# A change to a kernel

A Trainium2 kernel in Tile for eight cores. Each change is traced through the code before it is run; then its result is given, and at the end why.

## The inputs

From the reference program:

~~~python
D_MODEL = 4096
BATCH = 1
SEQ = 256
DEPTH = 2
HEAD_DIM = 128
GRID_W = 64
Q_BLOCK = 128
NORM_EPS = 1e-6
NEG_INF = -1e30
A_HEADS = 16
A_KV_HEADS = 4
ROPE_THETA = 10000.0
B_HEADS = 16
NA_ROWS_MAX = 8
NA_COLS = 16
C_HEADS = 32
C_KV_HEADS = 8
C_WINDOW = 128
A_Q = A_HEADS * HEAD_DIM
A_KV = A_KV_HEADS * HEAD_DIM
B_W = B_HEADS * HEAD_DIM
AB_WIDTH = A_Q + B_W
AB_IN = A_Q + 2 * A_KV + 3 * B_W + AB_WIDTH
C_Q = C_HEADS * HEAD_DIM
C_KV = C_KV_HEADS * HEAD_DIM
C_IN = C_Q + 2 * C_KV + C_Q
N_EVEN = (DEPTH + 1) // 2
N_ODD = DEPTH // 2
kernel_name = "hybrid_gqa_natten_swa_gated_encoder"
_drawn_inputs = setup_float32
def setup_float32(seed: int = 0) -> dict:
    key = jax.random.key(0)
    ks = jax.random.split(key, 12)
    f32 = jnp.float32
    x = jax.random.normal(ks[0], (BATCH, SEQ, D_MODEL), f32)
    norm_w = 1.0 + 0.02 * jax.random.normal(ks[1], (DEPTH, D_MODEL), f32)
    w_in_ab = jax.random.normal(ks[2], (N_EVEN, D_MODEL, AB_IN), f32) * D_MODEL ** -0.5
    w_out_ab = jax.random.normal(ks[3], (N_EVEN, AB_WIDTH, D_MODEL), f32) * AB_WIDTH ** -0.5
    q_norm_a = 1.0 + 0.02 * jax.random.normal(ks[4], (N_EVEN, HEAD_DIM), f32)
    k_norm_a = 1.0 + 0.02 * jax.random.normal(ks[5], (N_EVEN, HEAD_DIM), f32)
    rpb_b = 0.1 * jax.random.normal(ks[6], (N_EVEN, B_HEADS, 2 * NA_ROWS_MAX - 1, 2 * NA_COLS - 1), f32)
    w_in_c = jax.random.normal(ks[7], (N_ODD, D_MODEL, C_IN), f32) * D_MODEL ** -0.5
    w_out_c = jax.random.normal(ks[8], (N_ODD, C_Q, D_MODEL), f32) * C_Q ** -0.5
    sink_c = 0.5 * jax.random.normal(ks[9], (N_ODD, C_HEADS), f32)
    final_norm_w = 1.0 + 0.02 * jax.random.normal(ks[10], (D_MODEL,), f32)
    return {"x": x, "norm_w": norm_w, "w_in_ab": w_in_ab, "w_out_ab": w_out_ab,
            "q_norm_a": q_norm_a, "k_norm_a": k_norm_a, "rpb_b": rpb_b,
            "w_in_c": w_in_c, "w_out_c": w_out_c, "sink_c": sink_c,
            "final_norm_w": final_norm_w}
def setup_float32(seed=0):
    import zlib
    import numpy as np
    out = dict(_drawn_inputs(seed))
    spreads = {}
    factors = {'norm_w': 8.0,
     'q_norm_a': 8.0,
     'k_norm_a': 8.0,
     'rpb_b': 7.11,
     'sink_c': 5.417,
     'final_norm_w': 2.852}
    for name, (base, spread) in spreads.items():
        noise = np.random.default_rng([zlib.crc32(name.encode()), seed]).standard_normal(out[name].shape)
        drawn = base * np.exp(spread * noise) if base else spread * noise
        out[name] = __import__('jax').numpy.asarray(drawn.astype(out[name].dtype))
    for name, factor in factors.items():
        out[name] = (out[name] * factor).astype(out[name].dtype)
    return out
def setup_inputs():
    return {k: jnp.asarray(v).astype(jnp.bfloat16) for k, v in setup_float32(0).items()}
~~~

## The kernel

This version passes the check below. Parts that the changes do not touch are left out, as marked.

~~~python
import math
import numpy as np
import ml_dtypes
from concourse import mybir, bass
F32 = mybir.dt.float32
BF = mybir.dt.bfloat16
I32 = mybir.dt.int32
F16 = mybir.dt.float16
FR = mybir.dt.float32r
S16 = 1.0 / 16
ACT = mybir.ActivationFunctionType
OP = mybir.AluOpType
AX = mybir.AxisListType
D = 4096
# ... lines 15 to 27 left out
def _tables():
# ... lines 29 to 35 left out
    ident = np.eye(128, dtype=np.float32)
# ... lines 37 to 43 left out
    kc = np.arange(64)
    nmask = np.where((kc[None, :] >= cs[:, None]) & (kc[None, :] < cs[:, None] + 16), 0.0, NEG).astype(np.float32)
    negd = np.zeros((128, 2, 256), np.float32)
# ... lines 47 to 52 left out
def kernel(tc, ins, outs):
# ... lines 54 to 59 left out
    pid = nc.partition_id()
# ... lines 61 to 63 left out
    w_c = ins["w_in_c"][0]
    wo_ab = ins["w_out_ab"][0]
    wo_c = ins["w_out_c"][0]
    out = outs[0]
    with tc.sbuf_pool(name="cst", bufs=1) as cst, tc.sbuf_pool(name="wp", bufs=7) as wp, \
# ... lines 69 to 72 left out
        ident = ident_t[:]
# ... lines 74 to 76 left out
        rev, negd = cb[:, 0:128], cb[:, 128:640]
        nwr2 = cst.tile([6, 128], BF, name="nwr2")
        cf = cst.tile([128, 192], F32, name="cf")
        nmask = cf[:, 128:192]
        ident_ft = cst.tile([128, 128], F32, name="ident_ft")
        ident_f = ident_ft[:]
        ones_bf = cst.tile([128, 128], BF, name="ones_bf")
        nc.vector.memset(ones_bf[:], 1.0)
        ident_h = cst.tile([128, 128], F16, name="ident_h")
        nc.vector.tensor_copy(ident_h[:], ident)
        nc.gpsimd.tensor_copy(ident_f, ident)
        ones_h = cst.tile([128, 1], F16, name="ones_h")
# ... lines 89 to 95 left out
        def pst(shape, dt, tag, nm):
            return ps.tile(shape, dt, name=nm, tag=tag)
        def rsqrt_small(dst, ssum, n, scl):
            v = wk.tile([128, n], F32, name="nr_v", tag="nr_v%d" % n)
            nc.vector.tensor_scalar(out=v[:], in0=ssum, scalar1=scl, scalar2=EPS, op0=OP.mult, op1=OP.add)
            ib = wk.tile([128, n], I32, name="nr_i", tag="nr_i%d" % n)
            nc.vector.tensor_scalar(out=ib[:], in0=v[:].bitcast(I32), scalar1=1, scalar2=None, op0=OP.logical_shift_right)
            y = wk.tile([128, n], F32, name="nr_y", tag="nr_y%d" % n)
            nc.vector.tensor_scalar(out=y[:].bitcast(I32), in0=ib[:], scalar1=-1.0, scalar2=float(0x5F3759DF), op0=OP.mult, op1=OP.add)
            t = wk.tile([128, n], F32, name="nr_t", tag="nr_t%d" % n)
            for it in range(3):
                nc.vector.tensor_tensor(out=t[:], in0=y[:], in1=y[:], op=OP.mult)
                nc.vector.scalar_tensor_tensor(out=t[:], in0=t[:], scalar=-0.5, in1=v[:], op0=OP.mult, op1=OP.mult)
                nc.vector.scalar_tensor_tensor(out=(dst if it == 2 else y[:]), in0=t[:], scalar=1.5, in1=y[:], op0=OP.add, op1=OP.mult)
        def bcast_cols(col, dst, nm):
            pb = pst([128, 256], F32, "att", "pb_" + nm)
            for tb in range(2):
                dg = wk.tile([128, 128], F32, name="dg", tag="th")
                nc.vector.tensor_scalar(out=dg[:], in0=ident_f, scalar1=col[:, tb:tb + 1], scalar2=None, op0=OP.mult)
                nc.tensor.matmul(pb[:, tb * 128:(tb + 1) * 128], lhsT=ones_f[:], rhs=dg[:], start=True, stop=True)
# ... lines 116 to 122 stand in the diff
                hs_.append(t)
                for k in range(0, 16, step):
# ... lines 125 to 146 stand in the diff
                def gather(dst, src, sem, cc=cc):
                    inc = cc.remote_dma_broadcast_einops(dst, src, remote_sem=sem, repeat=AG)
                    cc.wait_inc(sem, inc, acquire=[dst])
# ... lines 150 to 159 stand in the diff
                        nc.sync.dma_start(out=hv[nm, c // 4][:, c % 4 * 4:c % 4 * 4 + 4, :],
                                          in_=w_ab[c * 512:(c + 1) * 512, bass.ds(pid * 256 + oB + 2048 * i, 256)].rearrange("(t p) f -> p t f", p=128))
                wvb = lambda k, c0, n=128: hv["vb", k // 16][:, k % 16, c0:c0 + n]
                wqb = lambda: None
                wkb = lambda: None
                wqb.chunk = lambda c: hv["qb", c // 4][:, c % 4 * 4:c % 4 * 4 + 4, :]
                wkb.chunk = lambda c: hv["kb", c // 4][:, c % 4 * 4:c % 4 * 4 + 4, :]
                wrq, wrk = [], []
                nc.sync.dma_start(out=cf[:], in_=c_f32[:, :])
                nc.sync.dma_start(out=cb[:], in_=c_bf[:, 128:768])
                nc.sync.dma_start(out=nwr2[0:4, :], in_=ins["norm_w"][1, bass.ds(pid * 512, 512)].rearrange("(t p) -> t p", p=128))
                nc.sync.dma_start(out=nwr2[4:5, :], in_=ins["q_norm_a"][:, :])
                nc.sync.dma_start(out=nwr2[5:6, :], in_=ins["k_norm_a"][:, :])
                rp = cst.tile([128, 2, 2, 256], BF, name="rp", tag="S2a")
                rtab = ins["rpb_b"][0]
                def load_rp(r):
                    for h in range(2):
                        src = bass.AP(tensor=rtab.tensor, offset=rtab.offset + h * 465 + (7 - r) * 31 + 15 - 63,
                                      ap=[[1, 64], [31, 4], [1, 64]])
                        nc.sync.dma_start(
                            out=rp[(r % 2) * 64:(r % 2) * 64 + 64, h, r // 2, :].rearrange("p (a b) -> p a b", a=4), in_=src)
                wkv_t = big.tile([128, 32, 128], BF, name="wkv", tag="K")
                for k in range(0, 32, 8):
                    nc.sync.dma_start(out=wkv_t[:, k:k + 8, :], in_=w_ab[k * 128:(k + 8) * 128, bass.ds(pid * 128 + 2048, 128)].rearrange("(t p) f -> p t f", p=128))
                    load_rp(k // 8)
                wkv = lambda k, c0, n=128: wkv_t[:, k, c0:c0 + n]
                wqa = wblock("qa", w_ab, bass.ds(pid * 256, 256))
                oG = 2048 + 1024 + 6144
                xs = cst.tile([128, 2, 512], BF, name="xs", tag="S2b")
                nc.sync.dma_start(out=xs[:], in_=x[:, bass.ds(pid * 512, 512)].rearrange("(b p) f -> p b f", p=128))
                slp = cst.tile([128, 4], F32, name="slp")
                nc.sync.dma_start(out=slp[:], in_=c_sl[bass.ds(pid, 1), :, :].rearrange("a p f -> (a p) f"))
                snk_b = cst.tile([128, 4], BF, name="snk_b")
                nc.sync.dma_start(out=snk_b[:], in_=ins["sink_c"][0:1, :].to_broadcast([128, 4]))
                fwb = cst.tile([128, 512], BF, name="fwb")
                nc.sync.dma_start(out=fwb[:], in_=ins["final_norm_w"][None, :].to_broadcast([128, 512]))
                wgB = wblock("gB", w_ab, bass.ds(pid * 256 + oG + 2048, 256))
                wgA = wblock("gA", w_ab, bass.ds(pid * 256 + oG, 256))
                wo1 = {}
# ... lines 199 to 241 stand in the diff
                            eng.tensor_copy(t_[:, i:i + 2, :], wsrc.chunk(c)[:, i:i + 2, :])
                        dst.append(t_)
# ... lines 244 to 263 stand in the diff
                rsqrt_small(rs1[:], tot[:], 2, 1.0 / D)
                rb1 = cst.tile([128, 256], F32, name="rb1")
                bcast_cols(rs1, rb1[:], "x")
                rb1g = cst.tile([128, 256], F32, name="rb1g")
                nc.vector.tensor_scalar(out=rb1g[:], in0=rb1[:], scalar1=16.0, scalar2=None, op0=OP.mult)
                rs1g = cst.tile([128, 2], F32, name="rs1g")
                nc.vector.tensor_scalar(out=rs1g[:], in0=rs1[:], scalar1=16.0, scalar2=None, op0=OP.mult)
                rb1x2 = rb1[:].unsqueeze(1).to_broadcast([128, 2, 256])
                btab = cst.tile([128, 2, 2, 256], F32, name="btab", tag="S4")
                for h in range(2):
                    pbt = pst([128, 2, 256], F32, "att", "pbt")
                    for qb in range(2):
                        nc.tensor.matmul(pbt[:, qb, :], lhsT=rev, rhs=rp[:, h, qb, :], start=True, stop=True)
                    for qb in range(2):
                        nc.vector.scalar_tensor_tensor(out=btab[:, h, qb, :].rearrange("p (a b) -> p a b", a=4), in0=pbt[:, qb, :].rearrange("p (a b) -> p a b", a=4), scalar=1.0 / SCALE, in1=nmask.unsqueeze(1).to_broadcast([128, 4, 64]), op0=OP.mult, op1=OP.add)
                qbT = cst.tile([128, 2, 256], F32, name="qbT", tag="S1a")
                kbT = cst.tile([128, 2, 256], F32, name="kbT", tag="S1b")
                vb = cst.tile([128, 2, 256], F16, name="vb")
                nc.vector.tensor_tensor(out=qbT[:], in0=acc_q[:], in1=rb1x2, op=OP.mult)
                nc.vector.tensor_tensor(out=kbT[:], in0=acc_k[:], in1=rb1x2, op=OP.mult)
                for tb in range(2):
                    nc.scalar.activation(out=vb[:, tb, :], in_=acc_v[:, tb, :], func=ACT.Copy, scale=rs1g[:, tb:tb + 1])
                def unit(w, c0, rhs_of, ks, nm, accs=None, start=True, stop=True):
                    a = accs if accs is not None else pst([128, 256], F32, "acc", nm)
                    for i, k in enumerate(ks):
                        nc.tensor.matmul(a[:], lhsT=w(k, c0), rhs=rhs_of(k),
                                         start=start and i == 0, stop=stop and i == len(ks) - 1)
                    return a
                xk = lambda k: xT[:, k, :]
                def scores(qT, kT, nm):
                    s = pst([128, 2, 256], F32, "att", "s_" + nm)
                    for qb in range(2):
                        nc.tensor.matmul(s[:, qb, :], lhsT=qT[:, qb * 128:(qb + 1) * 128], rhs=kT, start=True, stop=True)
                    return s
                def softmax_tab(s, tab, sink=None):
                    sp = wk.tile([128, 2, 256], F32, name="sp", tag="sp")
                    m = wk.tile([128, 2], F32, name="m", tag="m")
                    for qb in range(2):
                        nc.vector.tensor_tensor_reduce(out=sp[:, qb, :], in0=s[:, qb, :], in1=tab[:, qb, :], scale=SCALE,
# ... lines 303 to 305 left out
                    nc.vector.tensor_scalar(out=nb[:], in0=m[:], scalar1=-1.0, scalar2=None, op0=OP.mult)
                    return exp_norm(sp, nb, None, sink)
                def exp_norm(sp, nb, sc, sink=None):
                    p = wk.tile([128, 2, 256], F16, name="p", tag="p")
                    sm = wk.tile([128, 2], F32, name="sm", tag="sm")
                    for qb in range(2):
                        nc.scalar.activation(out=p[:, qb, :], in_=sp[:, qb, :], func=ACT.Exp, bias=nb[:, qb:qb + 1],
                                             scale=(1.0 if sc is None else sc[:, qb:qb + 1]), accum_out=sm[:, qb:qb + 1])
                    if sink is not None:
                        es = wk.tile([128, 2], F32, name="es", tag="es")
                        nc.scalar.activation(out=es[:], in_=nb[:], func=ACT.Exp, bias=sink, scale=1.0)
                        nc.vector.tensor_tensor(out=sm[:], in0=sm[:], in1=es[:], op=OP.add)
                    ri = wk.tile([128, 2], F32, name="ri", tag="ri")
                    nc.vector.reciprocal(ri[:], sm[:])
                    for qb in range(2):
                        nc.vector.tensor_scalar(out=p[:, qb, :], in0=p[:, qb, :], scalar1=ri[:, qb:qb + 1], scalar2=None, op0=OP.mult)
                    return p
                def pvt_(p, nm):
                    pt = pst([128, 2, 256], F16, "att", "pt_" + nm)
# ... lines 325 to 327 left out
                    pts = wk.tile([128, 2, 256], F16, name="pts", tag="pts")
                    nc.vector.tensor_copy(pts[:], pt[:])
                    return pts
                def pvo(pts, vsl, nm):
                    o = pst([128, 256], F32, "att", "o_" + nm)
                    for kb in range(2):
                        nc.tensor.matmul(o[:], lhsT=vsl(kb), rhs=pts[:, kb, :], start=kb == 0, stop=kb == 1)
                    os_ = wk.tile([128, 256], F32, name="os", tag="os", bufs=3)
                    nc.scalar.copy(os_[:], o[:])
                    return os_
                def gated(a, rb, o, ydst):
                    g = wk.tile([128, 256], F32, name="g", tag="g")
                    nc.vector.tensor_tensor(out=g[:], in0=a[:], in1=rb, op=OP.mult)
                    th = wk.tile([128, 256], F32, name="th", tag="th")
# ... lines 342 to 359 stand in the diff
                sB = [scores(qbT[:, h, :], kbT[:, h, :], "B%d" % h) for h in range(2)]
                pB = [softmax_tab(sB[h], btab[:, h]) for h in range(2)]
                ptB, oBt = {}, {}
                def after_q(i):
                    if i == 5:
                        ptB[0] = pvt_(pB[0], "B0")
                    elif i == 6:
                        ptB[1] = pvt_(pB[1], "B1")
# ... lines 368 to 385 stand in the diff
                vpid = nc.vector.partition_id()
                nc.vector.tensor_copy(kz[:], ev_kv[:, bass.ds(vpid // 2, 1), :].rearrange("p a f -> p (a f)"))
                nc.vector.tensor_copy(vz[:], ev_kv[:, bass.ds(vpid // 2 + 4, 1), :].rearrange("p a f -> p (a f)"))
                for b in range(4):
                    nc.gpsimd.tensor_copy(ks_[b * 32:b * 32 + 32, :], kz[(b ^ 1) * 32:(b ^ 1) * 32 + 32, :])
                sqq = cst.tile([128, 3, 256], F16, name="sqq")
                nc.scalar.activation(out=sqq[:, 2, :], in_=kz[:], func=ACT.Square, scale=S16)
                qz = cst.tile([128, 2, 256], F32, name="qz")
                qs_ = cst.tile([128, 2, 256], F32, name="qs_", tag="S1a")
                for h in range(2):
                    nc.vector.tensor_tensor(out=qz[:, h, :], in0=a_q[h][:], in1=rb1[:], op=OP.mult)
                nc.scalar.activation(out=sqq[:, 0:2, :], in_=qz[:], func=ACT.Square, scale=S16)
                for b in range(4):
                    eng = nc.gpsimd.tensor_copy if b % 2 else nc.scalar.copy
                    eng(qs_[b * 32:b * 32 + 32, :, :], qz[(b ^ 1) * 32:(b ^ 1) * 32 + 32, :, :])
                a_g = {}
                def unit_h(w, c0, nm, mids):
                    a = pst([128, 256], F32, "acc", nm)
                    for q in range(4):
                        for f in mids.get(q, ()):
                            f()
                        unit(w, c0, xk, range(q * 8, q * 8 + 8), nm, accs=a, start=q == 0, stop=q == 3)
# ... lines 408 to 411 left out
                va = cst.tile([128, 2, 128], F16, name="va")
                qr = cst.tile([128, 2, 256], F32, name="qr")
                kr = cst.tile([128, 256], F32, name="kr")
                def v_tok():
                    pvt = pst([128, 2, 128], F16, "att", "pvt")
                    for tb in range(2):
                        nc.tensor.transpose(pvt[:, tb, :], vz[:, tb * 128:(tb + 1) * 128], ident_h[:])
                    nc.scalar.copy(va[:], pvt[:])
                def head_ms():
                    pss = pst([128, 3, 2], F32, "att", "pss")
                    for i in range(3):
                        for tb in range(2):
# ... lines 424 to 426 left out
                def rope():
# ... lines 428 to 431 left out
                    nc.vector.tensor_tensor(out=t4[:], in0=ks_[:], in1=sw[:, 1, :], op=OP.mult)
                    nc.vector.tensor_tensor(out=t3[:], in0=t3[:], in1=t4[:], op=OP.add)
                    nc.vector.tensor_tensor(out=kr[:], in0=t3[:], in1=rkb[:], op=OP.mult)
                    t1 = wk.tile([128, 2, 256], F32, name="t1", tag="sp")
                    t2 = wk.tile([128, 2, 256], F32, name="t2", tag="sp")
                    nc.vector.tensor_tensor(out=t1[:], in0=qz[:], in1=cw[:, 0:1, :].to_broadcast([128, 2, 256]), op=OP.mult)
                    nc.vector.tensor_tensor(out=t2[:], in0=qs_[:], in1=sw[:, 0:1, :].to_broadcast([128, 2, 256]), op=OP.mult)
                    nc.vector.tensor_tensor(out=qr[:], in0=t1[:], in1=t2[:], op=OP.add)
                a_g["B0"] = unit_h(wgB, 0, "a_gB0", {1: [v_tok], 2: [head_ms]})
            y1 = big.tile([128, 2, 8, 512], F16, name="y1", tag="B")
            yB, yA = y1[:, 0], y1[:, 1]
            with tc.collective(replica_groups=GROUP, shared_outs=[y1[:]], sems=2) as cc:
                s_yB, s_yA = cc.sems
                ysB = cst.tile([128, 2, 256], F16, name="ysB")
# ... lines 446 to 448 left out
                gather(yB, ysB[:].rearrange("p a f -> p (a f)"), s_yB, cc)
                sA = [scores(qr[:, h, :], kr[:], "A%d" % h) for h in range(2)]
                pA = []
                for h in range(2):
                    m = wk.tile([128, 2], F32, name="m", tag="m")
                    nc.vector.tensor_reduce(out=m[:], in_=sA[h][:], axis=AX.X, op=OP.max)
                    nb = wk.tile([128, 2], F32, name="nb", tag="nb")
                    nc.vector.scalar_tensor_tensor(out=nb[:], in0=m[:], scalar=-1.0, in1=scq[:, h * 2:h * 2 + 2], op0=OP.mult, op1=OP.mult)
                    pA.append(exp_norm(sA[h], nb, scq[:, h * 2:h * 2 + 2]))
                x0T = cst.tile([128, 4, 256], BF, name="x0T")
                def resid():
                    px0 = pst([128, 4, 256], BF, "att", "px0")
                    for u in range(4):
                        for tb in range(2):
                            nc.tensor.transpose(px0[:, u, tb * 128:(tb + 1) * 128], xs[:, tb, u * 128:(u + 1) * 128], ident)
                    nc.scalar.copy(x0T[:], px0[:])
                ptA, oAt = {}, {}
                vA = lambda kb: va[:, kb, :]
                def ptA_(h):
                    ptA[h] = pvt_(pA[h], "A%d" % h)
                def oA_(h):
# ... lines 470 to 479 stand in the diff
                s_h0, s_h1, s_h2, s_h3, s_ss = cc.sems
                yk = lambda k: y1[:, 1 - k // 16, k % 16 // 2, (k % 2) * 256:(k % 2) * 256 + 256]
                a_o = [unit(wo1f, u * 128, yk, range(16, 32), "a_o%d" % u, stop=False) for u in range(4)]
                x1T = cst.tile([128, 4, 256], F32, name="x1T", tag="S4")
                hs = cst.tile([128, 4, 256], F16, name="hs", tag="S2a")
                sq1 = cst.tile([128, 4, 256], BF, name="sq1", tag="S2b")
                pss2 = None
                for u in range(4):
                    unit(wo1f, u * 128, yk, range(16), "x", accs=a_o[u], start=False)
                    nc.vector.scalar_tensor_tensor(out=x1T[:, u, :], in0=a_o[u][:], scalar=16.0, in1=x0T[:, u, :], op0=OP.mult, op1=OP.add)
                    nc.vector.tensor_scalar(out=hs[:, u, :], in0=x1T[:, u, :], scalar1=nwc[:, 32 + u:33 + u], scalar2=S16, op0=OP.mult, op1=OP.mult)
                    nc.scalar.activation(out=sq1[:, u, :], in_=x1T[:, u, :], func=ACT.Square)
                    if u == 0:
                        gather(hg[:, 0], hs[:, 0, :], s_h0, cc)
                    elif u == 1:
                        gather(hg[:, 1], hs[:, 1, :], s_h1, cc)
                    elif u == 3:
                        gather(hg[:, 2], hs[:, 2, :], s_h2, cc)
                        gather(hg[:, 3], hs[:, 3, :], s_h3, cc)
                def hk(r, u):
                    return hg[:, u, r, :]
                b_kv = pst([128, 2, 256], F32, "acc", "b_kv")
                b_q = [pst([128, 2, 256], F32, "acc", "b_q%d" % i) for i in range(2)]
                def kvpart(r, u, first, last):
                    k = 4 * r + u
                    nc.tensor.matmul(b_kv[:, 0, :], lhsT=wkc(k, 0), rhs=hk(r, u), start=first, stop=last, skip_group_check=True)
                    for tb in range(2):
                        nc.tensor.matmul(b_kv[:, 1, tb * 128:(tb + 1) * 128], lhsT=hk(r, u)[:, tb * 128:(tb + 1) * 128], rhs=wkc(k, 128),
                                         start=False, stop=last, skip_group_check=True)
                def qpart(r, u, i, first, last):
                    k = 4 * r + u
# ... lines 511 to 550 stand in the diff
                nc.vector.tensor_tensor(out=kc[:], in0=b_kv[:, 0, :], in1=rb2[:], op=OP.mult)
# ... lines 552 to 559 stand in the diff
                s_y = cc.sems
# ... lines 561 to 567 stand in the diff
                def pt_(h, p):
                    return lambda: ptC.__setitem__(h, pvt_(p, "C%d" % h))
                def o_(h):
                    return lambda: oC.__setitem__(h, pvo(ptC[h], vs, "C%d" % h))
                def gates(i, mids):
                    a = pst([128, 256], F32, "acc", "b_g%d" % i)
                    for q in range(4):
                        for f in mids.get(q, ()):
# ... lines 576 to 586 stand in the diff
                gated(g0, rb2[:], oC[0], ys2[:, 0, :])
                gated(g1, rb2[:], oC[1], ys2[:, 1, :])
                gather(y2[0], ys2[:, 0:2, :].rearrange("p a f -> p (a f)"), s_y[0], cc)
                p2, p3 = smx(sC[2], 2), smx(sC[3], 3)
                g2 = gates(2, {3: [pt_(2, p2)]})
                g3 = gates(3, {0: [pt_(3, p3)], 1: [o_(2)], 2: [o_(3)]})
                gated(g2, rb2[:], oC[2], ys2[:, 2, :])
                gated(g3, rb2[:], oC[3], ys2[:, 3, :])
                gather(y2[1], ys2[:, 2:4, :].rearrange("p a f -> p (a f)"), s_y[1], cc)
            fint = big.tile([128, 2, 8, 257], F32, name="fint", tag="A")
            fin = [fint[:, i] for i in range(2)]
            with tc.collective(replica_groups=GROUP, shared_outs=[fint[:]], sems=2) as cc:
                s_f = cc.sems
                po = [pst([128, 512], F32, "acc", "po%d" % tb) for tb in range(2)]
                def outp(half, tb):
                    for r in range(8):
                        for j in range(2):
                            nc.tensor.matmul(po[tb][:], lhsT=y2[half][:, r, j * 256 + tb * 128:j * 256 + tb * 128 + 128], rhs=w2[half * 2 + j][:, r, :],
                                             start=half == 0 and r == 0 and j == 0, stop=half == 1 and r == 7 and j == 1)
                outp(0, 0)
                outp(0, 1)
                for tb in range(2):
                    outp(1, tb)
                    x2 = wk.tile([128, 512], F32, name="x2", tag="sp")
                    nc.vector.scalar_tensor_tensor(out=x2[:], in0=po[tb][:], scalar=16.0, in1=x1n[:, tb, :], op0=OP.mult, op1=OP.add)
                    fs = wk.tile([128, 257], F32, name="fs", tag="g")
                    junk = wk.tile([128, 512], BF, name="junk", tag="th")
                    nc.scalar.activation(out=junk[:], in_=x2[:], func=ACT.Square, accum_out=fs[:, 256:257])
                    nc.vector.tensor_tensor(out=fs[:, 0:256].bitcast(BF), in0=x2[:], in1=fwb[:], op=OP.mult)
                    gather(fin[tb], fs[:], s_f[tb], cc)
                for tb in range(2):
                    tf = wk.tile([128, 1], F32, name="tf", tag="tf")
                    nc.vector.tensor_reduce(out=tf[:], in_=fin[tb][:, :, 256:257].rearrange("p r a -> p (r a)"), axis=AX.X, op=OP.add)
                    rt = wk.tile([128, 1], F32, name="rt", tag="rt")
                    nc.scalar.activation(out=rt[:], in_=tf[:], func=ACT.Sqrt, scale=1.0 / D, bias=eps_t[:])
                    rf = wk.tile([128, 1], F32, name="rf", tag="rf")
                    nc.vector.reciprocal(rf[:], rt[:])
                    ob = wp.tile([128, 8, 512], BF, name="ob", tag="w")
# ... lines 625 to 627 left out
~~~

## The check

Each version is built for the chip and then run in the instruction-level simulator with its race detector on. The run must end, and the outputs must be finite and agree with the reference within bounds. A version can fail by a data race, a semaphore race, a deadlock, NaN or inf, wrong values, a read of memory that it has not written, or a refusal by the build. The simulator fills memory that was never written with NaN and refuses most reads of bytes that still belong to an earlier tile. Tile gives a tile its slot at its first write; tiles of one tag take their slots in the order in which the code first writes them, while other ready work may be reordered; a deadlock over slots is found when the kernel is built.

## Change 1, to the kernel above

~~~diff
--- before.py
+++ after.py
@@ -116,7 +116,7 @@
             nc.vector.tensor_copy(dst, pb[:])
         def wtile(nm):
             return wp.tile([128, 16, 256], BF, name="w_" + nm, tag="w")
-        def wblock(nm, src, col, step=8):
+        def wblock(nm, src, col, step=4):
             hs_ = []
             for half in range(2):
                 t = wtile(nm)
@@ -125,22 +125,24 @@
                     lo = (half * 16 + k) * 128
                     nc.sync.dma_start(out=t[:, k:k + step, :], in_=src[lo:lo + step * 128, col].rearrange("(t p) f -> p t f", p=128))
             return lambda k, c0, n=128, nk=None: (hs_[k // 16][:, k % 16, c0:c0 + n] if nk is None else hs_[k // 16][:, k % 16:k % 16 + nk, c0:c0 + n])
-        def wblock_u(nm, src, cols):
+        def wblock_u(nm, src, half, cols, step=4):
             sv = src.rearrange("(r u p) f -> p r u f", r=8, u=4)
-            hs_ = []
-            for half in range(2):
-                t = wp.tile([128, 2, 8, 256], BF, name="w_" + nm, tag="w")
-                hs_.append(t)
-                for u in range(2):
-                    off = 0
-                    for col, n in cols:
-                        nc.sync.dma_start(out=t[:, u, :, off:off + n], in_=sv[:, :, half * 2 + u, col])
-                        off += n
-            return lambda k, c0, n=128: hs_[(k % 4) // 2][:, k % 2, k // 4, c0:c0 + n]
+            t = wp.tile([128, 2, 8, 256], BF, name="w_" + nm, tag="w")
+            for u in range(2):
+                off = 0
+                for col, n in cols:
+                    for r in range(0, 8, step):
+                        nc.sync.dma_start(out=t[:, u, r:r + step, off:off + n], in_=sv[:, r:r + step, half * 2 + u, col])
+                    off += n
+            return t
         xT = big.tile([128, 32, 256], F16, name="xT", tag="A")
         xTr = big.tile([128, 32, 256], FR, name="xTr", tag="B")
         ev_kv = big.tile([128, 8, 256], F32, name="ev_kv")
         AG = "R p f -> S p R f"
+        ysA = cst.tile([128, 2, 256], F16, name="ysA")
+        held = cst.tile([1, 8], F16, name="held")
+        def hold(src):
+            nc.sync.dma_start(out=held[:], in_=src)
         with tc.manual_schedule(engines={PE, PEng}):
             with tc.collective(replica_groups=GROUP, shared_outs=[ev_kv[:]], sems=1) as cc:
                 s_kv, = cc.sems
@@ -150,10 +152,15 @@
                 oB = 2048 + 1024
                 xn = []
                 hv = {}
-                for c in range(8):
+                def load_x(c):
                     xc = wk.tile([128, 2, 512], BF, name="xc", tag="xc", bufs=4)
                     xn.append(xc)
                     nc.sync.dma_start(out=xc[:], in_=x[:, c * 512:(c + 1) * 512].rearrange("(b p) f -> p b f", p=128))
+                load_x(0)
+                load_x(1)
+                for c in range(8):
+                    if c > 1:
+                        load_x(c)
                     for i, nm in ((2, "vb"), (0, "qb"), (1, "kb")):
                         if c % 4 == 0:
                             hv[nm, c // 4] = wtile(nm)
@@ -199,43 +206,36 @@
                 for q in (2, 3, 0, 1):
                     t_ = wp.tile([128, 8, 512], BF, name="w_o1", tag="w")
                     wo1[q] = t_
-                    for k in range(0, 8, 4):
+                    for k in range(0, 8, 2):
                         lo = (q * 8 + k) * 128
-                        nc.sync.dma_start(out=t_[:, k:k + 4, :], in_=wo_ab[lo:lo + 512, :].rearrange("(t p) f -> p t f", p=128))
+                        nc.sync.dma_start(out=t_[:, k:k + 2, :], in_=wo_ab[lo:lo + 256, :].rearrange("(t p) f -> p t f", p=128))
                 wo1f = lambda k, c0, n=128: wo1[k // 8][:, k % 8, c0:c0 + n]
-                wkc = wblock_u("kc", w_c, [(bass.ds(pid * 128 + 4096, 128), 128), (bass.ds(pid * 128 + 5120, 128), 128)])
-                wq = [wblock_u("q%d" % i, w_c, [(bass.ds(pid * 512 + 256 * i, 256), 256)]) for i in range(2)]
-                wg = [wblock_u("g%d" % i, w_c, [(bass.ds(pid * 512 + 6144 + 256 * i, 256), 256)]) for i in range(2)]
-                woc = wo_c.rearrange("(r j p) f -> p r j f", r=8, j=4)
-                w2 = []
-                for j in range(4):
-                    t_ = wp.tile([128, 8, 512], BF, name="w_o2", tag="w")
-                    w2.append(t_)
-                    for r in range(0, 8, 4):
-                        nc.sync.dma_start(out=t_[:, r:r + 4, :], in_=woc[:, r:r + 4, j, :])
                 nwc = cst.tile([128, 38], F32, name="nwc")
                 pw = pst([128, 128], F32, "att", "pw")
-                for i in range(28):
+                for i in range(22):
                     nc.tensor.matmul(pw[:], lhsT=ones_bf[:], rhs=ones_bf[:], start=True, stop=True)
                 def nw_cols(src, n, off):
                     pnw = pst([128, n], BF, "att", "pnw")
                     nc.tensor.transpose(pnw[:], src[:], ident_t[0:n, 0:n])
                     nc.vector.tensor_copy(nwc[:, off:off + n], pnw[:])
                 nw_cols(nwr, 32, 0)
+                nwS = cst.tile([128, 32], F32, name="nwS")
+                nc.vector.tensor_scalar(out=nwS[:], in0=nwc[:, 0:32], scalar1=S16, scalar2=None, op0=OP.mult)
                 ssx = cst.tile([128, 2, 8], F32, name="ssx")
                 acc_q = pst([128, 2, 256], F32, "acc", "acc_q")
                 acc_k = pst([128, 2, 256], F32, "acc", "acc_k")
                 acc_v = pst([128, 2, 256], F32, "acc", "acc_v")
                 def xpose(c):
-                    px = pst([128, 4, 256], BF, "att", "px")
-                    for k in range(4):
-                        for tb in range(2):
-                            nc.tensor.transpose(px[:, k, tb * 128:(tb + 1) * 128], xn[c][:, tb, k * 128:(k + 1) * 128], ident)
                     for i in range(0, 4, 2):
+                        px = pst([128, 2, 256], BF, "att", "px")
+                        for k in range(2):
+                            for tb in range(2):
+                                nc.tensor.transpose(px[:, k, tb * 128:(tb + 1) * 128], xn[c][:, tb, (i + k) * 128:(i + k + 1) * 128], ident)
                         k0 = c * 4 + i
-                        nc.vector.tensor_tensor(out=xTr[:, k0:k0 + 2, :], in0=px[:, i:i + 2, :],
+                        for k in range(2):
+                            nc.scalar.activation(out=xT[:, k0 + k, :], in_=px[:, k, :], func=ACT.Copy, scale=nwS[:, k0 + k:k0 + k + 1])
+                        nc.vector.tensor_tensor(out=xTr[:, k0:k0 + 2, :], in0=px[:],
                                                 in1=nwc[:, k0:k0 + 2].unsqueeze(2).to_broadcast([128, 2, 256]), op=OP.mult)
-                        nc.scalar.activation(out=xT[:, k0:k0 + 2, :], in_=xTr[:, k0:k0 + 2, :].bitcast(F32), func=ACT.Copy, scale=S16)
                     for eng, wsrc, dst in ((nc.gpsimd, wqb, wrq), (nc.vector, wkb, wrk)):
                         t_ = wk.tile([128, 4, 256], FR, name="wr", tag="wr", bufs=4)
                         for i in range(0, 4, 2):
@@ -244,20 +244,32 @@
                     for tb in range(2):
                         junk = wk.tile([128, 512], BF, name="junk", tag="th")
                         nc.scalar.activation(out=junk[:], in_=xn[c][:, tb, :], func=ACT.Square, accum_out=ssx[:, tb, c:c + 1])
-                def proj1(c):
+                def proj1v(c):
                     for k in range(c * 4, c * 4 + 4):
                         for u in range(2):
                             nc.tensor.matmul(acc_v[:, u, :], lhsT=xT[:, k, u * 128:(u + 1) * 128], rhs=wvb(k, 0, 256), start=k == 0 and u == 0, stop=k == 31, skip_group_check=True)
+                def proj1(c):
                     for k in range(c * 4, c * 4 + 4):
                         for acc, w_ in ((acc_q, wrq), (acc_k, wrk)):
                             for u in range(2):
                                 nc.tensor.matmul(acc[:, u, :], lhsT=w_[c][:, k % 4, u * 128:(u + 1) * 128], rhs=xTr[:, k, :], start=k == 0 and u == 0, stop=k == 31, skip_group_check=True)
                 xpose(0)
                 for c in range(8):
+                    proj1v(c)
                     if c < 7:
                         xpose(c + 1)
                     proj1(c)
                 nw_cols(nwr2, 6, 32)
+                cw = cst.tile([128, 2, 256], F32, name="cw", tag="S2c")
+                sw = cst.tile([128, 2, 256], F32, name="sw")
+                nsw = cst.tile([128, 2], F32, name="nsw")
+                for b in range(4):
+                    nc.gpsimd.tensor_copy(nsw[b * 32:b * 32 + 32, :], nwc[(b ^ 1) * 32:(b ^ 1) * 32 + 32, 36:38])
+                for i in range(2):
+                    for o, col, dst in ((0, nwc[:, 36 + i:37 + i], cw), (64, nsw[:, i:i + 1], sw)):
+                        for lo, src in ((0, cf[0:64, o:o + 4].unsqueeze(2)), (64, cf[64:128, o:o + 64].unsqueeze(1))):
+                            nc.scalar.activation(out=dst[lo:lo + 64, i, :].rearrange("p (a b) -> p a b", a=4), in_=src.to_broadcast([64, 4, 64]),
+                                                 func=ACT.Copy, scale=col[lo:lo + 64, :])
                 rs1 = cst.tile([128, 2], F32, name="rs1")
                 tot = cst.tile([128, 2], F32, name="tot")
                 nc.vector.tensor_reduce(out=tot[:], in_=ssx[:], axis=AX.X, op=OP.add)
@@ -342,18 +354,18 @@
                     nc.scalar.activation(out=th[:], in_=g[:], func=ACT.Tanh, scale=0.5)
                     nc.vector.scalar_tensor_tensor(out=g[:], in0=th[:], scalar=1.0, in1=g[:], op0=OP.add, op1=OP.mult)
                     nc.vector.scalar_tensor_tensor(out=ydst, in0=g[:], scalar=0.5 * S16, in1=o[:], op0=OP.mult, op1=OP.mult)
-                def unit_r(src_of, chunk, ncol, nm, after=lambda i: None):
+                def unit_r(src_of, chunk, ncol, nm, eng, after=lambda i: None):
                     accs = [pst([128, 256], F32, "acc", nm + str(u)) for u in range(ncol // 128)]
                     for i in range(32 // chunk):
                         t_ = wk.tile([128, chunk, ncol], FR, name="wr2", tag="wr", bufs=4)
-                        (nc.gpsimd if i % 2 else nc.vector).tensor_copy(t_[:], src_of(i))
+                        eng(i)(t_[:], src_of(i))
                         for k in range(chunk):
                             for u in range(ncol // 128):
                                 nc.tensor.matmul(accs[u][:], lhsT=t_[:, k, u * 128:(u + 1) * 128], rhs=xTr[:, i * chunk + k, :],
                                                  start=i == 0 and k == 0, stop=i == 32 // chunk - 1 and k == chunk - 1)
                         after(i)
                     return accs
-                a_kv, = unit_r(lambda i: wkv_t[:, i * 8:i * 8 + 8, :], 8, 128, "a_kv")
+                a_kv, = unit_r(lambda i: wkv_t[:, i * 8:i * 8 + 8, :], 8, 128, "a_kv", lambda i: (nc.gpsimd.tensor_copy, nc.scalar.copy)[i % 2])
                 kvs = cst.tile([128, 256], F32, name="kvs")
                 nc.vector.tensor_tensor(out=kvs[:], in0=a_kv[:], in1=rb1[:], op=OP.mult)
                 gather(ev_kv[:], kvs[:], s_kv)
@@ -368,18 +380,7 @@
                     elif i == 7:
                         for h in range(2):
                             oBt[h] = pvo(ptB[h], lambda kb, h=h: vb[:, kb, h * 128:(h + 1) * 128], "B%d" % h)
-                a_q = unit_r(lambda i: wqa(i * 4, 0, 256, 4), 4, 256, "a_q", after_q)
-                cw = cst.tile([128, 2, 256], F32, name="cw", tag="S2c")
-                sw = cst.tile([128, 2, 256], F32, name="sw")
-                nsw = cst.tile([128, 2], F32, name="nsw")
-                for b in range(4):
-                    nc.gpsimd.tensor_copy(nsw[b * 32:b * 32 + 32, :], nwc[(b ^ 1) * 32:(b ^ 1) * 32 + 32, 36:38])
-                for i in range(2):
-                    for o, col, dst in ((0, nwc[:, 36 + i:37 + i], cw), (64, nsw[:, i:i + 1], sw)):
-                        nc.gpsimd.tensor_scalar(out=dst[0:64, i, :].rearrange("p (a b) -> p a b", a=4), in0=cf[0:64, o:o + 4].unsqueeze(2).to_broadcast([64, 4, 64]),
-                                                scalar1=col[0:64, :], scalar2=None, op0=OP.mult)
-                        nc.gpsimd.tensor_scalar(out=dst[64:128, i, :].rearrange("p (a b) -> p a b", a=4), in0=cf[64:128, o:o + 64].unsqueeze(1).to_broadcast([64, 4, 64]),
-                                                scalar1=col[64:128, :], scalar2=None, op0=OP.mult)
+                a_q = unit_r(lambda i: wqa(i * 4, 0, 256, 4), 4, 256, "a_q", lambda i: (nc.vector.tensor_copy, nc.gpsimd.tensor_copy)[i % 2], after_q)
                 kz = cst.tile([128, 256], F32, name="kz")
                 ks_ = cst.tile([128, 256], F32, name="ks_", tag="S1b")
                 vz = cst.tile([128, 256], F16, name="vz")
@@ -470,10 +471,27 @@
                     oAt[h] = pvo(ptA[h], vA, "A%d" % h)
                 a_g["A0"] = unit_h(wgA, 0, "a_gA0", {1: [resid], 3: [lambda: ptA_(0)]})
                 a_g["A1"] = unit_h(wgA, 128, "a_gA1", {0: [lambda: ptA_(1)], 1: [lambda: oA_(0)], 2: [lambda: oA_(1)]})
-                ysA = cst.tile([128, 2, 256], F16, name="ysA")
                 for h in range(2):
                     gated(a_g["A%d" % h], rb1g[:], oAt[h], ysA[:, h, :])
                 gather(yA, ysA[:].rearrange("p a f -> p (a f)"), s_yA, cc)
+                hold(ysA[0:1, 1, 0:8])
+                cols_c = [[(bass.ds(pid * 128 + 4096, 128), 128), (bass.ds(pid * 128 + 5120, 128), 128)]]
+                cols_c += [[(bass.ds(pid * 512 + 256 * i, 256), 256)] for i in range(2)]
+                wc_h = [[], [], []]
+                for half in range(2):
+                    for b in range(3):
+                        wc_h[b].append(wblock_u("c%d" % b, w_c, half, cols_c[b], step=8 if b == 0 else 4))
+                def halves(hs_):
+                    return lambda k, c0, n=128: hs_[(k % 4) // 2][:, k % 2, k // 4, c0:c0 + n]
+                wkc, wq = halves(wc_h[0]), [halves(wc_h[1]), halves(wc_h[2])]
+                wg = [halves([wblock_u("g%d" % i, w_c, half, [(bass.ds(pid * 512 + 6144 + 256 * i, 256), 256)]) for half in range(2)]) for i in range(2)]
+                woc = wo_c.rearrange("(r j p) f -> p r j f", r=8, j=4)
+                w2 = []
+                for j in range(4):
+                    t_ = wp.tile([128, 8, 512], BF, name="w_o2", tag="w")
+                    w2.append(t_)
+                    for r in range(0, 8, 2):
+                        nc.sync.dma_start(out=t_[:, r:r + 2, :], in_=woc[:, r:r + 2, j, :])
             hg = big.tile([128, 4, 8, 256], F16, name="hg", tag="A")
             ssg = big.tile([128, 8, 2], F32, name="ssg")
             with tc.collective(replica_groups=GROUP, shared_outs=[hg[:], ssg[:]], sems=5) as cc:
@@ -511,40 +529,47 @@
                     for j in range(2):
                         nc.tensor.matmul(b_q[i][:, j, :], lhsT=wq[i](k, j * 128), rhs=hk(r, u),
                                          start=first and j == 0, stop=last, skip_group_check=True)
-                for us in ((0,), (1,), (2, 3)):
-                    ks = [(r, u) for u in us for r in range(8)]
-                    for (r, u) in ks:
-                        kvpart(r, u, (r, u) == (0, 0), (r, u) == (7, 3))
+                def kv_all(us):
+                    for u in us:
+                        for r in range(8):
+                            kvpart(r, u, (r, u) == (0, 0), (r, u) == (7, 3))
+                def q_all(i, us, rs=range(8)):
+                    for u in us:
+                        for r in rs:
+                            qpart(r, u, i, (r, u) == (0, 0), (r, u) == (7, 3))
+                kv_all((0,))
+                for i in range(2):
+                    q_all(i, (0,))
+                pss2 = pst([128, 2], F32, "att", "pss2")
+                for tb in range(2):
+                    for u in range(4):
+                        nc.tensor.matmul(pss2[:, tb:tb + 1], lhsT=sq1[:, u, tb * 128:(tb + 1) * 128], rhs=ones_bf[:, 0:1], start=u == 0, stop=u == 3)
+                sss = cst.tile([128, 2], F32, name="sss")
+                nc.vector.tensor_copy(sss[:], pss2[:])
+                gather(ssg[:], sss[:], s_ss, cc)
+                for u in (1,):
+                    kv_all((u,))
                     for i in range(2):
-                        for (r, u) in ks:
-                            qpart(r, u, i, (r, u) == (0, 0), (r, u) == (7, 3))
-                    if us == (0,):
-                        pss2 = pst([128, 2], F32, "att", "pss2")
-                        for tb in range(2):
-                            for u in range(4):
-                                nc.tensor.matmul(pss2[:, tb:tb + 1], lhsT=sq1[:, u, tb * 128:(tb + 1) * 128], rhs=ones_bf[:, 0:1], start=u == 0, stop=u == 3)
-                        sss = cst.tile([128, 2], F32, name="sss")
-                        nc.vector.tensor_copy(sss[:], pss2[:])
-                        gather(ssg[:], sss[:], s_ss, cc)
-                    if us == (1,):
-                        tot2 = cst.tile([128, 2], F32, name="tot2")
-                        nc.vector.tensor_reduce(out=tot2[:], in_=ssg[:].rearrange("p r b -> p b r"), axis=AX.X, op=OP.add)
-                        rs2 = cst.tile([128, 2], F32, name="rs2")
-                        rsqrt_small(rs2[:], tot2[:], 2, 1.0 / D)
-                        nc.vector.tensor_scalar(out=rs2[:], in0=rs2[:], scalar1=16.0, scalar2=None, op0=OP.mult)
-                        rb2 = cst.tile([128, 256], F32, name="rb2")
-                        bcast_cols(rs2, rb2[:], "x1")
-                        x1n = cst.tile([128, 2, 512], F32, name="x1n")
-                        for tb in range(2):
-                            pxn = pst([128, 512], F32, "att", "pxn")
-                            for u in range(4):
-                                nc.tensor.transpose(pxn[:, u * 128:(u + 1) * 128], x1T[:, u, tb * 128:(tb + 1) * 128], ident_f)
-                            nc.scalar.copy(x1n[:, tb, :], pxn[:])
-                        snk = cst.tile([128, 4], F32, name="snk")
-                        nc.vector.tensor_copy(snk[:], snk_b[:])
-                        ctab = big.tile([128, 4, 512], F32, name="ctab", tag="K")
-                        for h in range(4):
-                            nc.vector.tensor_scalar(out=ctab[:, h, :], in0=negd, scalar1=slp[:, h:h + 1], scalar2=None, op0=OP.mult)
+                        q_all(i, (u,))
+                kv_all((2, 3))
+                tot2 = cst.tile([128, 2], F32, name="tot2")
+                nc.vector.tensor_reduce(out=tot2[:], in_=ssg[:].rearrange("p r b -> p b r"), axis=AX.X, op=OP.add)
+                rs2 = cst.tile([128, 2], F32, name="rs2")
+                rsqrt_small(rs2[:], tot2[:], 2, 1.0 / D)
+                nc.vector.tensor_scalar(out=rs2[:], in0=rs2[:], scalar1=16.0, scalar2=None, op0=OP.mult)
+                rb2 = cst.tile([128, 256], F32, name="rb2")
+                bcast_cols(rs2, rb2[:], "x1")
+                x1n = cst.tile([128, 2, 512], F32, name="x1n")
+                for tb in range(2):
+                    pxn = pst([128, 512], F32, "att", "pxn")
+                    for u in range(4):
+                        nc.tensor.transpose(pxn[:, u * 128:(u + 1) * 128], x1T[:, u, tb * 128:(tb + 1) * 128], ident_f)
+                    nc.scalar.copy(x1n[:, tb, :], pxn[:])
+                snk = cst.tile([128, 4], F32, name="snk")
+                nc.vector.tensor_copy(snk[:], snk_b[:])
+                ctab = big.tile([128, 4, 512], F32, name="ctab", tag="K")
+                for h in range(4):
+                    nc.vector.tensor_scalar(out=ctab[:, h, :], in0=negd, scalar1=slp[:, h:h + 1], scalar2=None, op0=OP.mult)
                 rb2x2 = rb2[:].unsqueeze(1).to_broadcast([128, 2, 256])
                 kc = cst.tile([128, 256], F16, name="kc")
                 vc = cst.tile([128, 2, 128], F16, name="vc")
@@ -552,8 +577,15 @@
                 for tb in range(2):
                     nc.scalar.activation(out=vc[:, tb, :], in_=b_kv[:, 1, tb * 128:(tb + 1) * 128], func=ACT.Copy, scale=rs2[:, tb:tb + 1])
                 qc = [cst.tile([128, 2, 256], F16, name="qc%d" % i, tag="S1" + "ab"[i]) for i in range(2)]
-                for i in range(2):
-                    nc.vector.tensor_tensor(out=qc[i][:], in0=b_q[i][:], in1=rb2x2, op=OP.mult)
+                sc = lambda h: scores(qc[h // 2][:, h % 2, :], kc[:], "C%d" % h)
+                sC = {}
+                q_all(0, (2, 3))
+                nc.vector.tensor_tensor(out=qc[0][:], in0=b_q[0][:], in1=rb2x2, op=OP.mult)
+                q_all(1, (2,))
+                for h in range(2):
+                    sC[h] = sc(h)
+                q_all(1, (3,))
+                nc.vector.tensor_tensor(out=qc[1][:], in0=b_q[1][:], in1=rb2x2, op=OP.mult)
             y2t = big.tile([128, 2, 8, 512], F16, name="y2t", tag="B")
             y2 = [y2t[:, i] for i in range(2)]
             with tc.collective(replica_groups=GROUP, shared_outs=[y2t[:]], sems=2) as cc:
@@ -561,7 +593,6 @@
                 def hk_all(k):
                     return hk(k // 4, k % 4)
                 ys2 = cst.tile([128, 4, 256], F16, name="ys2", tag="S2c")
-                sc = lambda h: scores(qc[h // 2][:, h % 2, :], kc[:], "C%d" % h)
                 smx = lambda s, h: softmax_tab(s, ctab[:, h, :].rearrange("p (a b) -> p a b", a=2), snk[:, h:h + 1])
                 vs = lambda kb: vc[:, kb, :]
                 ptC, oC = {}, {}
@@ -576,11 +607,8 @@
                             f()
                         unit(wg[i // 2], (i % 2) * 128, hk_all, range(q * 8, q * 8 + 8), "g", accs=a, start=q == 0, stop=q == 3)
                     return a
-                sC = {}
                 def s_(h):
                     return lambda: sC.__setitem__(h, sc(h))
-                for h in range(2):
-                    sC[h] = sc(h)
                 p0, p1 = smx(sC[0], 0), smx(sC[1], 1)
                 g0 = gates(0, {3: [pt_(0, p0)]})
                 g1 = gates(1, {0: [pt_(1, p1)], 1: [o_(0)], 2: [o_(1), s_(2), s_(3)]})
~~~

### Trace

1. Hunks in order.
 - `wblock` default `step=8` becomes 4, and its DMAs are split (tag "w").
 - `wblock_u` now makes one half per call and returns the tile, with r split by `step`.
 - `ysA` moves earlier. `held` [1,8] F16 and `hold` are added.
 - `load_x(0)` and `load_x(1)` are issued before the first weight chunk (tag "xc", 4 buffers).
 - wo1 DMAs go from 4 to 2 blocks. The kc/q/g/w2 loads leave this place. Warm-up goes from 28 to 22 matmuls. `nwS` is added.
 - `xpose` uses two half-size `px` (tag "att"). ScalarE reads `px` and writes `xT`; VectorE reads `px` and writes `xTr`.
 - `proj1` splits off `proj1v`. The `cw/sw/nsw` block moves up, with ScalarE replacing GpSimd for the scaling.
 - `unit_r` takes `eng`.
 - After `gather(yA...)` come `hold`, then the kc/q loads by half, then g, then w2.
 - The b_kv/b_q loops are reordered. The scores of heads 0 and 1 move before the next collective.

2. Weight DMAs. Is every block covered? `range(0, 16, 4)` gives k = 0, 4, 8, 12, each with rows `lo:lo+512`, so 16 blocks. For wo1, k = 0, 2, 4, 6 with 256 rows each covers 8 blocks. For w2, r = 0, 2, 4, 6 covers 8. In `wblock_u`, step 4 gives r = 0 and 4, and step 8 gives r = 0. `off` advances after the r loop, so the kc tile is filled at columns 0:128 and then 128:256. Coverage is complete.

3. Index of the new halves. `hs_[(k % 4) // 2][:, k % 2, k // 4, ...]`: for k = 4r+u, u = 3 picks half 1 and inner u 1, and the tile there holds `sv[:, r, half * 2 + u]` = index 3. For k = 0 it is half 0, u 0, r 0; for k = 31 it is half 1, u 1, r 7. `wc_h[0]` feeds `wkc`, and `wc_h[1]` and `wc_h[2]` feed `wq`. All names exist before `kvpart`, `qpart` and `gates` run.

4. Slot order of tag "w", 7 buffers. First writes are: 1–6 vb/qb/kb, 7–8 qa, 9–10 gB, 11–12 gA, 13–16 wo1 in order 2, 3, 0, 1. Then 17–19 are c0, c1, c2 half 0; 20–22 are the same with half 1; 23–26 g; 27–30 w2; 31–32 ob. Tile n needs n−7 earlier tiles released, and from tile 16 on the last of these is tile n−7. Could a reader need a tile whose slot is held by a later reader?
 - 16 (wo1[1]) needs 9 (gB half 0), released by the gB units, before the first wo1 matmul.
 - 17 needs gB half 1, and 18–19 need gA, all read before the residual projection.
 - 20–21 need wo1[2], wo1[3], read first over `range(16, 32)`. 22–23 need wo1[0], wo1[1], released at u = 3, before any b_kv matmul.
 - 24–26 need c0–c2 half 0, last read at u = 1.
 - 27–29 need c0–c2 half 1, last read at u = 3. 30–32 need g tiles, last read in `gates`, while w2[3] and `ob` are read later still.
 Every release precedes the demand in PE program order, so there is no cycle.

5. `hold`. `nc.sync.dma_start(out=held[:], in_=src)` reads `ysA[0:1, 1, 0:8]`, 8 F16 elements, into [1,8]. Who wrote them? `gated(a_g["A1"], ..., ysA[:, 1, :])`, just above. Can the sync queue block itself there? That gate needs wgA, xT and the A-head results, whose loads stand earlier than the hold; wo1 also stands earlier, and by step 4 its slots free up from gB. No load behind the hold feeds `ysA`. The gather and the hold both only read `ysA`. `held` is written once and read by none. Closed.

6. `ysA` is untagged and only its `tile()` call moves, so its first write is still the gate. `held` and `nwS` add about 16 + 128 bytes per partition; the total cannot be formed and the growth is small.

7. Loading of x. Order is `load_x(0)`, `load_x(1)`, c = 0 weights, c = 1 weights, `load_x(2)` and on. `xn` is appended in order 0..7. `load_x(4)` waits for slot 0, released after the transposes and squares of xpose(0); those read `xn[0]`, issued earlier. The load of `nwr` is in lines left out.

8. `xpose`. For i = 0, `px` [128,2,256] BF is 1 KiB, within a bank. Transposes take `xn[c][:, tb, (i + k) * 128:...]`: i = 0 gives blocks 0, 1 and i = 2 gives 2, 3. `xT[:, k0 + k, :]` is `px * nwS[:, k0 + k]`, with k0 up to 30 and so column 31 at most. `nwS` is written from `nwc[:, 0:32]` after `nw_cols(nwr, 32, 0)`. The old value was the product rounded to FR and then times 1/16; the new one is the product with nw/16, equal up to rounding.

9. Do ScalarE and VectorE now collide in the bank of `px`? Both read it, and the Trainium skill's PSUM page says that two engines' reads in one bank and quadrant raise `PSUM_COLLISION`. Tile orders any same-bank pair of two engines within a tensor, and both accesses are to one tile `px`. VectorE is thus not concurrent with ScalarE here. A bf16 read of PSUM is legal for both.

10. PE order around the projection: xpose(0), then proj1v(0), xpose(1), proj1(0). `proj1v(c)` reads `xT` of chunk c, written by xpose(c). The "wr" tag has 4 buffers and two tiles per chunk: xpose(c+1) writes with chunk c's still live, needing chunk c−1's released by proj1(c−1), which precedes. acc_v starts only at k = 0, u = 0; the u = 1 half then finds clear bits and overwrites.

11. `cw/sw`. `nsw` reads `nwc` columns 36:38, written by `nw_cols(nwr2, 6, 32)` directly above. `cf` was loaded by an earlier DMA. The ScalarE operands are out [64,4,64], in `cf[0:64, o:o+4]` or `cf[64:128, o:o+64]` broadcast to the same shape, and scale [64,1] at the same start partition 0 or 64. `scale` per partition is part of ACTIVATE. Tag S2c passes from `cw` to `ys2`; the reads of `cw` in `rope` come before `ys2`, and no printed S2c tile lies between the old and new place.

12. `unit_r`. The a_kv call passes `eng` positionally, and the a_q call passes `eng` then `after_q`. `scalar.copy` writes FR from bf16 weights in SBUF. Is ScalarE a valid producer of FR? It computes in fp32 and bf16 values need no rounding; the skill names no limit on this output, and the builder's own rule is not printed. This leaves some doubt. The tile [128,8,128] FR is 4 KiB, equal to the other "wr" tiles.

13. b_kv and b_q. `kv_all((0,))`, `kv_all((1,))`, `kv_all((2, 3))` visit all 32 pairs; start is at (0,0), stop at (7,3). For b_q[0]: u = 0, 1, then `q_all(0, (2, 3))`. For b_q[1]: u = 0, 1, then 2, then 3. Each bank has one starting matmul, and the second column half relies on clear bits, as the PSUM page permits for disjoint columns.

14. Early reads. `kc` reads b_kv after its last matmul. `qc[0]` follows the last matmul into b_q[0]; `sc(0)` and `sc(1)` use `qc[0]` and `kc`, both written. `qc[1]` follows `q_all(1, (3,))`; heads 2 and 3 are scored later in `gates(1...)`. `rb2` is written before `rb2x2` is formed.

15. Is there a wait cycle between cores? `gather(ssg...)` now follows the u = 0 q work, and `bcast_cols(rs2...)` follows `kv_all((2, 3))`. Each core sends `sss` before its PE reaches that broadcast, so all arrive. In "att", the two score tiles precede the next collective but no new att tile comes between them and their softmax, so the order of att first writes stays scores, `pt`, `o`.

16. Weighing. The riskiest new access is the double read of `px` by ScalarE and VectorE, closed by Tile's ordering of same-bank accesses within one tile. Next is the slot chain behind `hold`, closed by the count in step 4 and by the fact that the loads that feed `ysA` are issued before `hold(ysA[0:1, 1, 0:8])`. Residual doubt lies in the FR output of ScalarE and in the parts left out. The forecast is that the version passes.

Verdict before the run: it passes the check (chance of passing: 83 in 100).

### Result

The version passed the check.

## Why change 1 passed

A near version read memory that it had not written, or went out of bounds:

~~~text
concourse.bass_interp.WorkerFailure: Worker process crashed during simulation: 1 (exit code 1), 2 (exit code 1), 3 (exit code 1), 4 (exit code 1), 5 (exit code 1), 6 (exit code 1), 7 (exit code 1), 8 (exit code 1)
Worker 1 raised RuntimeError: Attempt to read data for sbuf tensor ysA_140 (id: 21) accessed memory that's uninitialized
(The other workers' errors are in this exception's `raised`, and on stderr.)
~~~

From that version to this one:

~~~diff
--- before.py
+++ after.py
@@ -142,7 +142,6 @@
         ysA = cst.tile([128, 2, 256], F16, name="ysA")
         held = cst.tile([1, 8], F16, name="held")
-        holds = [ysA[0:1, 1, 0:8]]
-        def hold(i):
-            nc.sync.dma_start(out=held[:], in_=holds[i])
+        def hold(src):
+            nc.sync.dma_start(out=held[:], in_=src)
         with tc.manual_schedule(engines={PE, PEng}):
             with tc.collective(replica_groups=GROUP, shared_outs=[ev_kv[:]], sems=1) as cc:
@@ -212,22 +211,4 @@
                         nc.sync.dma_start(out=t_[:, k:k + 2, :], in_=wo_ab[lo:lo + 256, :].rearrange("(t p) f -> p t f", p=128))
                 wo1f = lambda k, c0, n=128: wo1[k // 8][:, k % 8, c0:c0 + n]
-                hold(0)
-                cols_c = [[(bass.ds(pid * 128 + 4096, 128), 128), (bass.ds(pid * 128 + 5120, 128), 128)]]
-                cols_c += [[(bass.ds(pid * 512 + 256 * i, 256), 256)] for i in range(2)]
-                wc_h = [[], [], []]
-                for half in range(2):
-                    for b in range(3):
-                        wc_h[b].append(wblock_u("c%d" % b, w_c, half, cols_c[b], step=8 if b == 0 else 4))
-                def halves(hs_):
-                    return lambda k, c0, n=128: hs_[(k % 4) // 2][:, k % 2, k // 4, c0:c0 + n]
-                wkc, wq = halves(wc_h[0]), [halves(wc_h[1]), halves(wc_h[2])]
-                wg = [halves([wblock_u("g%d" % i, w_c, half, [(bass.ds(pid * 512 + 6144 + 256 * i, 256), 256)]) for half in range(2)]) for i in range(2)]
-                woc = wo_c.rearrange("(r j p) f -> p r j f", r=8, j=4)
-                w2 = []
-                for j in range(4):
-                    t_ = wp.tile([128, 8, 512], BF, name="w_o2", tag="w")
-                    w2.append(t_)
-                    for r in range(0, 8, 2):
-                        nc.sync.dma_start(out=t_[:, r:r + 2, :], in_=woc[:, r:r + 2, j, :])
                 nwc = cst.tile([128, 38], F32, name="nwc")
                 pw = pst([128, 128], F32, "att", "pw")
@@ -494,4 +475,22 @@
                     gated(a_g["A%d" % h], rb1g[:], oAt[h], ysA[:, h, :])
                 gather(yA, ysA[:].rearrange("p a f -> p (a f)"), s_yA, cc)
+                hold(ysA[0:1, 1, 0:8])
+                cols_c = [[(bass.ds(pid * 128 + 4096, 128), 128), (bass.ds(pid * 128 + 5120, 128), 128)]]
+                cols_c += [[(bass.ds(pid * 512 + 256 * i, 256), 256)] for i in range(2)]
+                wc_h = [[], [], []]
+                for half in range(2):
+                    for b in range(3):
+                        wc_h[b].append(wblock_u("c%d" % b, w_c, half, cols_c[b], step=8 if b == 0 else 4))
+                def halves(hs_):
+                    return lambda k, c0, n=128: hs_[(k % 4) // 2][:, k % 2, k // 4, c0:c0 + n]
+                wkc, wq = halves(wc_h[0]), [halves(wc_h[1]), halves(wc_h[2])]
+                wg = [halves([wblock_u("g%d" % i, w_c, half, [(bass.ds(pid * 512 + 6144 + 256 * i, 256), 256)]) for half in range(2)]) for i in range(2)]
+                woc = wo_c.rearrange("(r j p) f -> p r j f", r=8, j=4)
+                w2 = []
+                for j in range(4):
+                    t_ = wp.tile([128, 8, 512], BF, name="w_o2", tag="w")
+                    w2.append(t_)
+                    for r in range(0, 8, 2):
+                        nc.sync.dma_start(out=t_[:, r:r + 2, :], in_=woc[:, r:r + 2, j, :])
             hg = big.tile([128, 4, 8, 256], F16, name="hg", tag="A")
             ssg = big.tile([128, 8, 2], F32, name="ssg")
~~~

The easiest place to break is the read in `hold(ysA[0:1, 1, 0:8])`. It copies eight elements of `ysA` into `held`, which nothing reads; its use is to hold the later weight loads on the sync queue. Tile derives a read's wait for the write of its bytes only from accesses already traced, so the line that writes `ysA` must stand earlier in the code.

In the passing version `gated(a_g["A%d" % h], rb1g[:], oAt[h], ysA[:, h, :])` writes both halves first, and `hold` follows the gather. The read then depends on the h = 1 write.

The near version called `hold(0)` right after `wo1f`, before any line writing `ysA`. With no earlier writer there was nothing to wait for, and the copy read unwritten bytes: "Attempt to read data for sbuf tensor ysA_140 (id: 21) accessed memory that's uninitialized". Tile's dependencies run from earlier accesses to later ones; a later write can only be ordered after such a read. The rule is Tile's access tracking, and the message shows the effect.

The weight loads moved with the hold and still precede their first readers `kvpart`, `qpart`, `gates` and `outp`. The slot chain of tag "w" holds too, since the order of first writes is that of step 4 and the loads that feed `ysA` stand before the hold.

On a chip. No chip run of this version is shown, and a pass in the simulator leaves that open.

The trace in hindsight. The forecast was right. Step 5 decided it: it asked who wrote the eight elements and closed on `gated(a_g["A1"], ..., ysA[:, 1, :])`, just above the hold. Step 16 ranked the double read of `px` first and this second, for its slot chain; the near run failed on the held read itself.

One clause is false. Step 5 says of wo1 that "by step 4 its slots free up from gB". By the count of step 4 only tile 16, wo1[1], waits for gB half 0 (16 − 7 = 9); tiles 13, 14 and 15 need the sixth, seventh and eighth release, which the vb, qb, kb and qa tiles give. Those are loaded earlier still, so the conclusion of the step stands.

The pass settles the doubt in step 12: the build takes ScalarE's copy into FR. Step 7's `nwr` load and step 6's space total rested on left-out lines; the version built and ran with both.

To carry over. When a DMA is added only to delay later loads by reading a tile, check that the lines writing those bytes are traced before it, since Tile orders a read only after writes already in the code.
